# A change to a kernel

A Trainium2 kernel in Tile. Each change is traced through the code before it is run; then its result is given, and at the end why.

## The inputs

From the reference program:

~~~python
D_MODEL = 1024
BATCH = 1
SEQ = 512
DEPTH = 1
CONV_DIM = D_MODEL
CONV_KERNEL = 31
SSM_EXPAND = 2
SSM_DIM = SSM_EXPAND * D_MODEL
SSM_HEAD_DIM = 64
SSM_HEADS = SSM_DIM // SSM_HEAD_DIM
SSM_GROUPS = 4
SSM_STATE = 128
SSM_CONV = 4
SSM_CHUNK = 128
SSM_BC = 2 * SSM_GROUPS * SSM_STATE
FFN_DIM = 2816
FFN_CONV = 3
DN_ALPHA = (2 * DEPTH) ** 0.25
DN_BETA = (8 * DEPTH) ** -0.25
LN_EPS = 1e-5
RMS_EPS = 1e-5
IN_SIZES = (2 * CONV_DIM, SSM_DIM, SSM_DIM + SSM_BC, SSM_HEADS, D_MODEL, D_MODEL)
IN_DIM = sum(IN_SIZES)
DEPTH_2 = 2
N_META = 16
MIX_WIDTH = D_MODEL
ATTN_WIDTH = MIX_WIDTH // 2
CONV_WIDTH = MIX_WIDTH - ATTN_WIDTH
HEAD_DIM = 64
N_Q_HEADS = ATTN_WIDTH // HEAD_DIM
N_KV_HEADS = 2
GROUP = N_Q_HEADS // N_KV_HEADS
KV_WIDTH = N_KV_HEADS * HEAD_DIM
CONV_GROUPS = 8
CONV_K = 3
WINDOW = 128
BLOCK = 128
LEAD_PAD = BLOCK - N_META
ROPE_THETA = 500000.0
ROT_DIM = HEAD_DIM // 4
D_FF = 4 * D_MODEL
IN_WIDTH = ATTN_WIDTH + 2 * KV_WIDTH + 3 * CONV_WIDTH
def setup_inputs(seed=0):
    out = dict(first_inputs(seed))
    for name, value in second_inputs(seed + 1).items():
        if name != "x":
            out[name + "_2"] = value
    return out
def setup_inputs(seed=0):
    import zlib
    import numpy as np
    out = dict(_drawn_inputs(seed))
    spreads = {}
    factors = {'conv_dw_b': 4.177,
     'conv_ln_g': 3.74,
     'conv_ln_b': 7.72,
     'ssm_conv_b': 6.191,
     'ssm_d': 6.994,
     'ssm_norm_w': 3.715,
     'ffn_dw_b': 6.411,
     'sinks_2': 8.0}
    for name, (base, spread) in spreads.items():
        noise = np.random.default_rng([zlib.crc32(name.encode()), seed]).standard_normal(out[name].shape)
        drawn = base * np.exp(spread * noise) if base else spread * noise
        out[name] = __import__('jax').numpy.asarray(drawn.astype(out[name].dtype))
    for name, factor in factors.items():
        out[name] = (out[name] * factor).astype(out[name].dtype)
    return out
~~~

## The kernel

This version passes the check below. Parts that the changes do not touch are left out, as marked.

~~~python
from contextlib import ExitStack
import numpy as np
import concourse.bass as bass
import concourse.tile as tile
from concourse import mybir
from concourse._compat import with_exitstack
F32 = mybir.dt.float32
F32R = mybir.dt.float32r
BF16 = mybir.dt.bfloat16
I32 = mybir.dt.int32
AF = mybir.ActivationFunctionType
ALU = mybir.AluOpType
AX = mybir.AxisListType
PSUM = bass.MemoryType.PSUM
ALPHA = float(2.0 ** 0.25)
SHUF = list(range(8, 16)) + list(range(0, 8)) + list(range(16, 32))
VEC = [
    ("ln_in_g", 0, 8), ("ln_in_b", 0, 8), ("conv_dw_w", 0, 248), ("conv_dw_b", 0, 8),
    ("conv_ln_g", 0, 8), ("conv_ln_b", 0, 8), ("ssm_conv_w", 0, 96), ("ssm_conv_b", 0, 24),
    ("ssm_norm_w", 0, 16), ("ssm_d", 0, 16), ("ssm_dt_bias", 0, 1), ("ssm_a_log", 0, 1),
    ("ln1_g", 0, 8), ("ln1_b", 0, 8), ("ffn_dw_w", 0, 132), ("ffn_dw_b", 0, 44),
    ("ln2_g", 0, 8), ("ln2_b", 0, 8),
# ... lines 23 to 27 left out
VOFF = {}
NV = 0
# ... lines 30 to 32 left out
C_ID, C_ONE, C_MEAN, C_LAST = 0, 128, 256, 384
C_COS, C_SIN = 512, 512 + 528
NC32 = 512 + 2 * 528
B_ID, B_SSD, B_ATT, B_SEL = 0, 128, 640, 1152
# ... lines 37 to 39 left out
SEGX = [(16, 256, 128, 2), (272, 256, 128, 2)]
CH = 16
NBLK = 8 * 72 + 64 + 128 + 64 + 8 * 44 + 22 * 12 + 2 * (8 * 18 + 64 + 8 * 32 + 32 * 8 + 16 * 4)
NCHUNK = (NBLK + CH - 1) // CH
class Weights:
    def __init__(self, g, src, order):
        self.g, self.src, self.order = g, src, order
        self.raw, self.units, self.held = {}, {}, set()
        self.loaded = self.done = 0
    def hold(self, skip, n):
        u = (len(self.order) + 7) // 8 + skip
        assert u >= self.done, (u, self.done)
        self.held |= set(range(u, u + n))
    def _ahead(self, unit):
        g, nc = self.g, self.g.nc
        while self.loaded < min(NCHUNK, unit // 2 + 2):
            c = self.loaded
            r = g.wraw.tile([128, 2, 8, 128], F32, tag="raw", name="raw")
            nc.sync.dma_start(r, self.src[c].rearrange("p (u k m) -> p u k m", u=2, k=8))
            self.raw[c] = r
            self.loaded += 1
        while self.done < min(2 * NCHUNK, unit + AHEAD):
            u = self.done
            if u in self.held:
                hi, lo = (g.A("wheld").rearrange("p a b -> p (a b)")[:, 0:1024]
                          .rearrange("p (k m) -> p k m", k=8) for _ in range(2))
            else:
                hi = g.whi.tile([128, 8, 128], F32R, tag="whi", name="whi")
                lo = g.wlo.tile([128, 8, 128], F32R, tag="wlo", name="wlo")
            r = self.raw[u // 2][:, u % 2]
            g.act_copy(hi, r)
            g.tt(lo, r, hi.bitcast(F32), op=ALU.subtract)
            self.units[u] = (hi, lo)
            self.done += 1
    def take(self, desc):
        n = len(self.order)
        assert n < NBLK
        if n % 8 == 0:
            self._ahead(n // 8)
            self.units.pop(n // 8 - 1, None)
        self.order.append(desc)
        hi, lo = self.units[n // 8]
        return hi[:, n % 8], lo[:, n % 8]
class Gen:
    pass
@with_exitstack
def block_kernel(ctx, tc, xin, meta, wst, wdt, vec, c32, c16, out, order):
# ... lines 87 to 89 left out
    pool = lambda n, b, **k: ctx.enter_context(tc.tile_pool(name=n, bufs=b, **k))
    const = pool("const", 1)
    g.wraw, g.whi, g.wlo = pool("wraw", 2), pool("whi", NW), pool("wlo", NW)
    pa, pf, sm = pool("pa", NA), pool("pf", NF), pool("sm", 6)
    pp = pool("pp", 8, space=PSUM)
    ws = Weights(g, wst, order)
    ctx.enter_context(tc.manual_schedule())
    def A(name, dt=F32R):
        return pa.tile([128, 2, 528], dt, tag="A", name=name)
    def F(name, dt=F32):
        return pf.tile([128, 528], dt, tag="F", name=name)
    def PM(name="pm"):
        return pp.tile([128, 512], F32, tag="p", name=name)
    def PX(name="px"):
        return pp.tile([128, 512], F32, tag="p", name=name)
    def S(shape, name, dt=F32):
        return sm.tile(shape, dt, tag=name, name=name)
    clk = {"pe": 0.0, "dve": 0.0, "act": 0.0}
    free = lambda ap: int(np.prod(ap.shape[1:]))
    def tt(o, a, b, op):
        clk["dve"] += 0.07 + 1.04e-3 * free(o)
        return nc.vector.tensor_tensor(o, a, b, op=op)
    def stt(o, a, c, b, op0, op1):
        clk["dve"] += 0.07 + 1.04e-3 * free(o)
        return nc.vector.scalar_tensor_tensor(o, a, c, b, op0=op0, op1=op1)
    def ts(o, a, c, d, **k):
        clk["dve"] += 0.07 + 0.52e-3 * free(o)
        return nc.vector.tensor_scalar(o, a, c, d, **k)
    def act(o, a, f, **k):
        clk["act"] += 0.2 + 0.833e-3 * free(o)
        return nc.scalar.activation(o, a, f, **k)
    def acopy(o, a):
        clk["act"] += 0.2 + 0.833e-3 * free(o)
        return nc.scalar.copy(o, a)
    def mmul(o, a, b, start, stop):
        n = free(b)
        clk["pe"] += 0.85e-3 * max(n, 64) * 2 if b.dtype == F32 else (0.42e-3 * n if n >= 256 else 0.21)
        r = nc.tensor.matmul(o, a, b, start=start, stop=stop)
        if g.mark:
            MARKS.append((r.ins.name, g.mark))
            g.mark = None
        return r
    def transpose(o, a, i):
        clk["pe"] += 0.11
        return nc.tensor.transpose(o, a, i)
    g.tt, g.act_copy, g.A = tt, acopy, A
    g.mark = None
    def mark(x):
        g.mark = x
    tasks, fill = [], []
    clk["tick"] = 0.0
    def start(gen, rate=None):
        t = [gen, rate, 0.0, 0.0]
        tasks.append(t)
        return t
    def step(t):
        try:
            t[3] = clk["pe"] + (next(t[0]) or 0.0)
            return True
        except StopIteration:
            if t in tasks:
                tasks.remove(t)
            return False
    def finish(t):
        while step(t):
            pass
    def tick():
        dt = clk["pe"] - clk["tick"]
        if dt < 1.2:
            return
        clk["tick"] = clk["pe"]
        clk["dve"] = max(clk["dve"], clk["pe"] - 5.0)
        for t in list(tasks):
            if t[1] is None:
                n = 0
                while clk["dve"] < clk["pe"] + 0.5 and n < 3 and clk["pe"] >= t[3] and step(t):
                    n += 1
                continue
            t[2] = min(t[2] + t[1] * dt, 2.0)
            while t[2] >= 1.0 and clk["pe"] >= t[3]:
                t[2] -= 1.0
                if not step(t):
                    break
        while fill and clk["dve"] < clk["pe"] - 0.5:
            was = clk["dve"]
            if not step(fill[0]):
                fill.pop(0)
            elif clk["dve"] == was:
                break
    cc = const.tile([128, C_COS], F32, tag="cc", name="cc")
    cb16 = const.tile([128, NC16], BF16, tag="cb16", name="cb16")
    vv = const.tile([128, NV], F32, tag="vv", name="vv")
    xr = []
    for i in range(4):
        t = A(f"xr{i}", F32)
        nc.sync.dma_start(t.rearrange("p a b -> p (a b)")[:, 0:1024], xin[i * 128:(i + 1) * 128, :])
        xr.append(t.rearrange("p a b -> p (a b)")[:, 0:1024])
        if i == 0:
            nc.scalar.dma_start(cc, c32[:, 0:C_COS])
            nc.scalar.dma_start(vv, vec)
            nc.scalar.dma_start(cb16, c16)
    ident, ones, mean, last = (cc[:, o:o + 128] for o in (C_ID, C_ONE, C_MEAN, C_LAST))
    identb = cb16[:, B_ID:B_ID + 128]
    mask_ssd = cb16[:, B_SSD:B_SSD + 512]
    mask_att = cb16[:, B_ATT:B_ATT + 512].rearrange("p (r k) -> p r k", r=2)
    sel = cb16[:, B_SEL:B_SEL + 32]
    def V(name, i=0, l=0):
        o = VOFF[name, l] + i
        return vv[:, o:o + 1]
    for name, n in (("conv_dw_w", 248), ("conv_ln_g", 8), ("conv_ln_b", 8), ("ssm_conv_w", 96),
                    ("ssm_conv_b", 24), ("ffn_dw_w", 66), ("ffn_dw_b", 22)):
        o = VOFF[name, 0]
        ts(vv[:, o:o + n], vv[:, o:o + n], 0.5, None, op0=ALU.mult)
    H = V
    def rsqrt(v, p, n):
        y, t = S([128, 4], "rs_y"), S([128, 4], "rs_t")
        y, t = y[:p, :n], t[:p, :n]
        ts(t.bitcast(I32), v.bitcast(I32), 1, None, op0=ALU.logical_shift_right)
        ts(y.bitcast(I32), t.bitcast(I32), -1.0, 1597463007.0, op0=ALU.mult, op1=ALU.add)
        for _ in range(3):
            tt(t, y, y, op=ALU.mult)
            stt(t, t, -0.5, v, op0=ALU.mult, op1=ALU.mult)
            stt(y, t, 1.5, y, op0=ALU.add, op1=ALU.mult)
        return y
    def colsum(acc, tk, nt):
        ps = PX("pcs")
        for j in range(nt):
            mmul(ps[:tk, j:j + 1], acc[:, j * tk:(j + 1) * tk], ones[:, 0:1], start=True, stop=True)
        return ps[:tk, :nt]
    def meansq(acc, tk, nt, width, eps):
        ps = colsum(acc, tk, nt)
        v = S([128, 4], "msv")[:tk, :nt]
        ts(v, ps, 1.0 / width, eps, op0=ALU.mult, op1=ALU.add)
        return v
    def rstd_bcast(acc, tk, nt, width, eps, square=False):
        yield 1.2
        v = meansq(acc, tk, nt, width, eps)
# ... lines 227 to 238 left out
        return ps[:, 0:nt * tk]
    def split(dst, src, lo_src=None):
        acopy(dst[0], src)
        tt(dst[1], src, dst[0].bitcast(F32), op=ALU.subtract)
    def gemm(acts, name, segs, mt, kt0=0):
        pss = [PM() for _ in segs]
        n = len(acts)
        for k in range(n):
            hi, lo = ws.take((name, kt0 + k, mt))
            for p, (c0, cn) in zip(pss, segs):
                mmul(p[:, :cn], hi, acts[k][:, 0, c0:c0 + cn], start=(k == 0), stop=False)
                mmul(p[:, :cn], hi, acts[k][:, 1, c0:c0 + cn], start=False, stop=False)
            for p, (c0, cn) in zip(pss, segs):
                mmul(p[:, :cn], lo, acts[k][:, 0, c0:c0 + cn], start=False, stop=(k == n - 1))
            tick()
        return [p[:, :cn] for p, (c0, cn) in zip(pss, segs)]
    def gemm_ab(acts, name, ms, segs, evac, then=None, kt0=0, first=None, again=False, bank=False):
        n = len(acts)
        blk, pss = {}, {}
# ... lines 258 to 290 left out
        def __init__(self, cn):
            self.t, self.cn, self.n, self.prev = F("sum")[:, :cn], cn, 0, None
        def square(self, x):
            self.flush()
            if self.n == 0:
                act(self.t, x, AF.Square)
            else:
                self.prev = F("sq")[:, :self.cn]
                act(self.prev, x, AF.Square)
            self.n += 1
        def flush(self):
            if self.prev is not None:
                tt(self.t, self.t, self.prev, op=ALU.add)
                self.prev = None
            return self.t
    ALL = [(0, 512)]
    def layer_norm(tiles, seg, cb, acc=None):
        c0, cn, tk, nt = seg
        sl = slice(c0, c0 + cn)
        if acc is None:
            acc = F("lnacc")[:, :cn]
            tt(acc, tiles[0][:, sl], tiles[1][:, sl], op=ALU.add)
            for i in range(2, 8):
                tt(acc, acc, tiles[i][:, sl], op=ALU.add)
                yield
        yield 1.2
        mu = PX("pmu")[:, :cn]
        mmul(mu, mean, acc, start=True, stop=True)
        yield 0.6
        sq = Sum(cn)
        for i in range(8):
            x = tiles[i][:, sl]
            tt(x, x, mu, op=ALU.subtract)
            sq.square(x)
            yield
        sq.flush()
        r = yield from rstd_bcast(sq.t, tk, nt, 1024, 1e-5)
        for i in range(8):
            x = tiles[i][:, sl]
            tt(x, x, r, op=ALU.mult)
            cb(i)
            yield
    def run(gen):
        for _ in gen:
            pass
# ... lines 336 to 353 left out
    xts = []
    for f in range(9):
        if f < 8:
# ... lines 357 to 359 left out
            t = F("xt")[:, 0:512]
            act(t, ps, AF.Identity, scale=V("ln_in_g", f), bias=V("ln_in_b", f))
            xts.append(t)
        if f:
            h_ = hA[f - 1]
            nc.vector.tensor_copy(h_[:, 0, 0:512], xts[f - 1])
            tt(h_[:, 1, 0:512], xts[f - 1], h_[:, 0, 0:512].bitcast(F32), op=ALU.subtract)
    vts, cts = {}, {}
    def conv31():
        for i in range(8):
            while i not in vts:
                yield
            v = vts[i]
            if i % 2 == 0:
                ct = A(f"c{i}", F32)
            c = cts[i] = ct[:, i % 2, 0:512]
            act(c, v, AF.Identity, scale=H("conv_dw_w", i * 31 + 30), bias=V("conv_dw_b", i))
            for j in range(29, -1, -1):
                s = 30 - j
                stt(c[:, s:], v[:, :512 - s], H("conv_dw_w", i * 31 + j), c[:, s:],
                    op0=ALU.mult, op1=ALU.add)
                yield
            del vts[i]
    mark("glu")
    conv = [conv31(), 1.0, 0.0, 0.0]
    for i in range(8):
        pa_, = gemm(hA, "w_in", ALL, i)
        pg_, = gemm(hA, "w_in", ALL, 8 + i)
        if i % 2 == 0:
            v_t = A(f"v{i}", F32)
        v = v_t[:, i % 2, 0:512]
        act(v, pg_, AF.Tanh, scale=0.5)
        stt(v, v, 1.0, pa_, op0=ALU.add, op1=ALU.mult)
        vts[i] = v
        if i == 0:
            fill.append(conv)
    DT = {}
    def time_steps():
        raw = A("wdt", F32).rearrange("p a b -> p (a b)")[:, 0:1024]
        nc.scalar.dma_start(raw, wdt)
        wh, wl = (A(f"wdt{j}").rearrange("p a b -> p (a b)")[:, 0:1024] for j in range(2))
        split((wh, wl), raw)
        ps = PM("pdt")
        for k in range(8):
            sl = slice(k * 128, (k + 1) * 128)
            mmul(ps, wh[:, sl], hA[k][:, 0, 0:512], start=(k == 0), stop=False)
            mmul(ps, wh[:, sl], hA[k][:, 1, 0:512], start=False, stop=False)
            mmul(ps, wl[:, sl], hA[k][:, 0, 0:512], start=False, stop=(k == 7))
        yield
        x = F("dtx")[:, 0:512]
# ... lines 410 to 414 left out
        act(e, e, AF.Exp, scale=-1.0)
# ... lines 416 to 426 left out
        tt(u, u, s, op=ALU.mult)
        ts(x, x, 0.0, None, op0=ALU.max)
        stt(x, u, 2.0, x, op0=ALU.mult, op1=ALU.add)
        ah = S([128, 1], "ahead")
        act(ah, V("ssm_a_log"), AF.Exp)
        ts(s, x, ah, -1.0, op0=ALU.mult, op1=ALU.mult)
        nc.vector.memset(e, 0.0)
        for c in range(4):
            nc.vector.tensor_tensor_scan(u[:, c * 128:(c + 1) * 128], s[:, c * 128:(c + 1) * 128],
                                         e[:, c * 128:(c + 1) * 128], 0.0, op0=ALU.add, op1=ALU.add)
        yield
        ahl = F("ahl", BF16)[:, 0:512]
        nc.vector.memset(ahl[96:128], 0.0)
        for p in range(3):
            q = slice(32 * p, 32 * p + 32)
            if p:
                acopy(s[q], u[q])
            for j in range(p):
                acopy(ahl[q], s[q])
                tt(s[q], s[q], ahl[q], op=ALU.subtract)
            acopy(ahl[q], s[q] if p else u[q])
        acopy(x[32:64], u[32:64])
        yield
        tok = A("tok", F32).rearrange("p a b -> p (a b)")[:, 0:640].rearrange("p (i c h) -> p i c h", i=5, c=4)
        dtT, nacs, dtds, cd, tmp = (tok[:, i] for i in range(5))
        pt = PX("pdt2")
        for c in range(4):
            transpose(pt[:, c * 64:(c + 1) * 64], x[:64, c * 128:(c + 1) * 128], ident[:64, :64])
        pv = pt[:, 0:256].rearrange("p (c h) -> p c h", c=4)
        nc.vector.tensor_copy(dtT, pv[:, :, 0:32])
        ts(nacs, pv[:, :, 32:64], -1.0, None, op0=ALU.mult)
        pl = PX("plast")
        mmul(pl[:, 0:128], last, nacs.rearrange("p c h -> p (c h)"), start=True, stop=True)
        plv = pl[:, 0:128].rearrange("p (c h) -> p c h", c=4)
        act(cd, plv, AF.Exp, scale=-1.0)
        tt(tmp, nacs, plv, op=ALU.subtract)
        act(tmp, tmp, AF.Exp)
        tt(dtds, dtT, tmp, op=ALU.mult)
        DT["t"] = ahl, dtT, nacs, dtds, cd
    XG, YN = {}, {}
    def xbc_tile(m, dst):
        ps, = gemm(hA, "w_in", ALL, 32 + m)
        act(dst, ps, AF.Identity, scale=H("ssm_conv_w", m * 4 + 3), bias=H("ssm_conv_b", m))
        for j in (2, 1, 0):
            s = 3 - j
            stt(dst[:, s:], ps[:, :512 - s], H("ssm_conv_w", m * 4 + j), dst[:, s:],
                op0=ALU.mult, op1=ALU.add)
        th = F("th")[:, 0:512]
        act(th, dst, AF.Tanh)
        stt(dst, th, 1.0, dst, op0=ALU.add, op1=ALU.mult)
    def ssd_in(gr):
        bc = A(f"bc{gr}", F32)
        xbc_tile(16 + gr, bc[:, 0, 0:512])
        xbc_tile(20 + gr, bc[:, 1, 0:512])
        xs = [A(f"x{gr}_{j}", F32) for j in range(2)]
        for j in range(4):
            xbc_tile(4 * gr + j, xs[j // 2][:, j % 2, 0:512])
        XG[gr] = (bc, xs)
    def ssd_core(gr):
        ahl, dtT, nacs, dtds, cd = DT["t"]
# ... lines 487 to 492 left out
        cbs = F("cbs")[:, 0:512]
# ... lines 494 to 497 left out
        btok = F("btok")[:, 0:384]
        acopy(btok, pbt[:, 0:384])
        pend = []
        def flush():
            while pend:
                pend.pop(0)()
        for hf in range(2):
            X = xs_[hf]
# ... lines 506 to 535 left out
            for t in range(2):
# ... lines 537 to 549 left out
                for r in range(2):
# ... lines 551 to 559 left out
                    tt(dec, dec, cbs, op=ALU.mult)
                    def products(t=t, r=r, py=py, dec=dec, e=e, xt=xt, X=X, hf=hf):
                        hc = 64 * (2 * t + r)
                        for c in range(4):
                            sl = slice(c * 128, (c + 1) * 128)
                            mmul(py[64 * r:64 * r + 64, sl], xt[:, c, hc:hc + 64], dec[:, sl],
                                 start=True, stop=True)
                        if r:
                            x_ = X[:, t, 0:512]
                            stt(x_, x_, V("ssm_d", 4 * gr + 2 * hf + t), py, op0=ALU.mult, op1=ALU.add)
                            tt(x_[:, 128:512], x_[:, 128:512], e, op=ALU.add)
# ... lines 571 to 573 left out
    def ssd_gate(gr):
        _, xs_ = XG.pop(gr)
        acc = F("zacc")[:, 0:512]
        for j in range(4):
            ps, = gemm(hA, "w_in", ALL, 16 + 4 * gr + j)
            y = xs_[j // 2][:, j % 2, 0:512]
            th = F("zth")[:, 0:512]
            act(th, ps, AF.Tanh, scale=0.5)
            stt(th, th, 1.0, ps, op0=ALU.add, op1=ALU.mult)
            stt(y, th, 0.5, y, op0=ALU.mult, op1=ALU.mult)
            if j == 0:
                act(acc, y, AF.Square)
            else:
                sq = F("sq")[:, 0:512]
                act(sq, y, AF.Square)
                tt(acc, acc, sq, op=ALU.add)
        return start(ssd_norm(gr, acc, xs_), 0.8)
    def ssd_norm(gr, acc, xs_):
        r = yield from rstd_bcast(acc, 128, 4, 512, 1e-5)
        for j in range(4):
            y = xs_[j // 2][:, j % 2, 0:512]
            stt(y, y, V("ssm_norm_w", 4 * gr + j), r, op0=ALU.mult, op1=ALU.mult)
            yn = A(f"yn{gr}_{j}")
            split((yn[:, 0, 0:512], yn[:, 1, 0:512]), y)
            YN[4 * gr + j] = yn
            yield
    CN = {}
    def conv_norm():
        def cb(i):
            x = cts[i]
            w = F("cw")[:, 0:512]
            act(w, x, AF.Identity, scale=H("conv_ln_g", i), bias=H("conv_ln_b", i))
            act(x, x, AF.Tanh, scale=H("conv_ln_g", i), bias=H("conv_ln_b", i))
            stt(x, x, 1.0, w, op0=ALU.add, op1=ALU.mult)
            CN[i] = A(f"cn{i}")
            split((CN[i][:, 0, 0:512], CN[i][:, 1, 0:512]), x)
            del cts[i]
        yield from layer_norm([cts[i] for i in range(8)], (0, 512, 128, 4), cb)
    gate = {}
    def gate_tile(which, m):
        pg, = gemm(hA, "w_in", ALL, 56 + 8 * which + m)
        if which == 1:
            t = F("gb")[:, 0:512]
        else:
            if m % 2 == 0:
                gate["t"] = A(f"ga{m}", F32)
            t = gate["t"][:, m % 2, 0:512]
        act(t, pg, AF.Tanh, scale=0.5)
        gate[which, m] = t
    part = {}
    def ssm_out(half, m):
        ps, = gemm([YN[8 * half + k] for k in range(8)], "w_ssm_out", ALL, m, kt0=8 * half)
        if half == 0:
            if m % 2 == 0:
                part["t"] = A(f"part{m}", F32)
            part[m] = part["t"][:, m % 2, 0:512]
            acopy(part[m], ps)
        else:
            t = gate.pop((1, m))
            tt(part[m], part[m], ps, op=ALU.add)
            stt(part[m], t, 1.0, part[m], op0=ALU.add, op1=ALU.mult)
    mix = []
    def conv_out(m):
        ps, = gemm([CN[k] for k in range(8)], "w_conv_out", ALL, m)
        t = gate.pop((0, m))
        stt(t, t, 1.0, ps, op0=ALU.add, op1=ALU.mult)
        tt(t, t, part[m], op=ALU.add)
        x = A(f"mix{m}")
        act(x[:, 0, 0:512], t, AF.Copy, scale=0.5)
        stt(x[:, 1, 0:512], t, 0.5, x[:, 0, 0:512].bitcast(F32), op0=ALU.mult, op1=ALU.subtract)
        mix.append(x)
    mark("C0")
    t = start(time_steps(), 0.5)
    step(t)
    ssd_in(0)
    finish(t)
    t = start(ssd_core(0), 0.45)
    mark("C1")
    ssd_in(1)
    finish(t)
    mark("z0")
    ssd_gate(0)
    t = start(ssd_core(1), 0.45)
    mark("C2")
    ssd_in(2)
    finish(t)
# ... lines 660 to 670 left out
    ssd_gate(2)
    mark("C3")
    ssd_in(3)
    t = start(ssd_core(3), 0.45)
    mark("ga")
    for m in range(2, 8):
        gate_tile(0, m)
    finish(t)
    mark("z3")
    n = ssd_gate(3)
    mark("gb01")
    finish(conv)
    gate_tile(1, 0)
    gate_tile(1, 1)
    finish(n)
    t = start(conv_norm(), 0.4)
    mark("ssm1")
    for m in range(8):
        if m < 6:
            gate_tile(1, m + 2)
        ssm_out(1, m)
    finish(t)
    mark("conv_out")
    ws.hold(8, 6)
    for m in range(8):
        conv_out(m)
    RS = {}
# ... lines 698 to 702 left out
        c0, cn = SEG512[si][:2]
# ... lines 704 to 713 left out
    def x_seg(si):
        c0, cn, tk, nt = SEG512[si]
        return 16 + c0, cn, tk, nt
    def ln1(si):
        c0, cn, _, _ = SEG512[si]
        def cb(i):
            x = RS[i][:, 16 + c0:16 + c0 + cn]
            hi, lo = hA[i][:, 0, c0:c0 + cn], hA[i][:, 1, c0:c0 + cn]
            act(hi, x, AF.Identity, scale=V("ln1_g", i), bias=V("ln1_b", i))
            ts(x, x, V("ln1_g", i), V("ln1_b", i), op0=ALU.mult, op1=ALU.add)
            tt(lo, x, hi.bitcast(F32), op=ALU.subtract)
        yield
        yield from layer_norm([RS[i] for i in range(8)], x_seg(si), cb, RS["acc", si])
# ... lines 727 to 731 left out
    def conv3(dst, ps, m):
        act(dst, ps, AF.Identity, scale=V("ffn_dw_w", m * 3 + 2), bias=V("ffn_dw_b", m))
        for j in (1, 0):
            s = 2 - j
            stt(dst[:, s:], ps[:, :512 - s], V("ffn_dw_w", m * 3 + j), dst[:, s:],
                op0=ALU.mult, op1=ALU.add)
# ... lines 738 to 758 left out
    for m in ms[6:]:
        ps, = gemm(hA, "w_ffn_up", ALL, m)
        up_evac(m, 1, ps)
    def pre_tile(i, nxt, sl, sq):
        gain, l, dst = nxt["gain"], nxt["layer"], nxt["acts"]
        x, hi, lo = h[i][:, sl], dst[i][:, 0, sl], dst[i][:, 1, sl]
        act(hi, x, AF.Copy, scale=V(gain, i, l))
        stt(lo, x, V(gain, i, l), hi.bitcast(F32), op0=ALU.mult, op1=ALU.subtract)
        sq.square(x)
    def pre_scale(sq, seg, nxt):
        c0, cn, tk, nt = seg
        sq.flush()
        ps = yield from rstd_bcast(sq.t, tk, nt, 1024, 1e-6, nxt["square"])
        acopy(nxt["rb"][:, c0:c0 + cn], ps)
    def ln2(si):
        c0, cn, tk, nt = x_seg(si)
        seg = SEG528[si]
        sl = slice(seg[0], seg[0] + seg[1])
        sq = Sum(264)
        def cb(i):
            ts(h[i][:, c0:c0 + cn], h[i][:, c0:c0 + cn], V("ln2_g", i), V("ln2_b", i),
               op0=ALU.mult, op1=ALU.add)
            if si == 0:
                nc.sync.dma_start(h[i][:, 0:16], meta[:, i * 16:(i + 1) * 16])
            pre_tile(i, pre, sl, sq)
        yield
        yield from layer_norm(h, (c0, cn, tk, nt), cb, RS["acc", si])
        scales.append(start(pre_scale(sq, seg, pre)))
    def post_pre(fs, sums, segs, si, gain, l, nxt):
        c0, cn, tk, nt = segs[si]
        sl = slice(c0, c0 + cn)
        yield
        sums[si].flush()
        r = yield from rstd_bcast(sums[si].t, tk, nt, 1024, 1e-6)
        sq = Sum(cn)
        for i in range(8):
            f = fs[i][:, sl]
            stt(f, f, V(gain, i, l), r, op0=ALU.mult, op1=ALU.mult)
            tt(h[i][:, sl], h[i][:, sl], f, op=ALU.add)
            if nxt is None:
                (nc.sync if i % 2 else nc.scalar).dma_start(out[i, :, c0 - 16:c0 - 16 + cn], h[i][:, sl])
            else:
                pre_tile(i, nxt, sl, sq)
            yield
        if nxt is not None:
            scales.append(start(pre_scale(sq, segs[si], nxt)))
    def normed(ys, gain, l, seg, dst):
        c0, cn, tk, nt = seg
        sl = slice(c0, c0 + cn)
        sq = Sum(cn)
        for i in range(4):
            sq.square(ys[i][:, sl])
# ... lines 811 to 818 left out
    def attention(l, Q, KH, KL, vt, vm, ys, norm, norms, pace):
        def unit(b, i):
            if b == 0:
                q0, nq, k0, nk, j0 = 0, 16, 0, 16, 128
            elif b == 1:
                q0, nq, k0, nk, j0 = 16, 128, 0, 144, 112
            else:
                q0, nq, k0, nk, j0 = 16 + 128 * (b - 1), 128, 16 + 128 * (b - 2), 256, 0
            ps = PX("psc")[:nq, 0:2 * nk].rearrange("p (r k) -> p r k", r=2)
            q = Q[i]
            for j, (a, kk) in enumerate(((0, KH), (1, KH), (0, KL))):
                mmul(ps, q[:, a, q0:q0 + nq], kk[:, :, k0:k0 + nk], start=(j == 0), stop=False)
            mmul(ps, identb[:, :nq], mask_att[:, :, j0:j0 + nk], start=False, stop=True)
            so = VOFF["sinks", l] + 2 * i
            sk = vv[:nq, so:so + 2]
            st = S([128, 6, 2], "att")
            m, nm, es, sm_, den = (st[:nq, j, :] for j in range(5))
            nc.vector.tensor_reduce(m, ps, axis=AX.X, op=ALU.max)
            stt(m, m, 0.125, sk, op0=ALU.mult, op1=ALU.max)
            ts(nm, m, -1.0, None, op0=ALU.mult)
            tt(es, sk, m, op=ALU.subtract)
            p = F("p")[:nq, 0:2 * nk].rearrange("p (r k) -> p r k", r=2)
            for r in range(2):
                act(p[:, r, :], ps[:, r, :], AF.Exp, scale=0.125, bias=nm[:, r:r + 1],
                    accum_out=sm_[:, r:r + 1])
            act(es, es, AF.Exp)
            yield 2.0
            tt(den, sm_, es, op=ALU.add)
            nc.vector.reciprocal(den, den)
            for r in range(2):
                ts(p[:, r, :], p[:, r, :], den[:, r:r + 1], None, op0=ALU.mult)
            yield 2.0
            if b < 2:
                kbs = [(0, 16, vm)] + ([(16, 128, vt[:, 0, :])] if b else [])
            else:
                kbs = [(0, 128, vt[:, b - 2, :]), (128, 128, vt[:, b - 1, :])]
            pt = PX("ppt")
            pT = F("pT")[:, 0:512]
            for j, (o, n, _) in enumerate(kbs):
                for r in range(2):
                    c = (2 * j + r) * 128
                    transpose(pt[:n, c:c + nq], p[:, r, o:o + n], ident[:nq, :nq])
            v3 = lambda t, j, n: t[:n, 256 * j:256 * j + 256].rearrange("p (r q) -> p r q", r=2)[:, :, :nq]
            if b < 2:
                for j, (o, n, _) in enumerate(kbs):
                    acopy(v3(pT, j, n), v3(pt, j, n))
            else:
                acopy(pT, pt)
            yield 1.5
            po = PX("po")
            for j, (o, n, v) in enumerate(kbs):
                for r in range(2):
                    mmul(po[64 * r:64 * r + 64, :nq], v[:n, 64 * r:64 * r + 64],
                         pT[:n, (2 * j + r) * 128:(2 * j + r) * 128 + nq],
                         start=(j == 0), stop=(j == len(kbs) - 1))
            acopy(ys[i][:, q0:q0 + nq], po[:, :nq])
        live = []
        for b in range(0 if l == 0 else 1, 5):
            for i in range(4):
                live.append(start(unit(b, i), 1.0))
                step(live[-1])
                yield 2.5 if b == 0 else pace
                if (b, i) == (3, 0):
                    for t in live[:-1]:
                        finish(t)
                    norms.append(start(norm(0)))
        for t in live:
            finish(t)
        norms.append(start(norm(1)))
    def operand(gain, layer, square):
        return {"gain": gain, "layer": layer, "square": square,
                "acts": [A(f"pre{i}") for i in range(8)], "rb": F("rb")}
# ... lines 891 to 896 left out
    def begin_ln2():
        h.extend(RS[i] for i in range(8))
        pend.append(start(ln2(0)))
    ws.hold(22, 4)
    gemm_ab(ff, "w_ffn_down", range(4, 8), SEG512, residual, begin_ln2, again=True)
    pend.append(start(ln2(1)))
    S528 = [(0, 264), (264, 264)]
    for l in range(2):
        psegs = SEG528 if l == 0 else SEGX
        gsegs = [(c0, cn) for (c0, cn, _, _) in psegs]
        one = S528 if l == 0 else [(16, 512)]
        w_in, w_out, w_up, w_down = (f"{n}{l}" for n in ("w_in_2_", "w_out_2_", "w_up_2_", "w_down_2_"))
        trig = A("trig", F32)
        nc.sync.dma_start(trig.rearrange("p a b -> p (a b)"), c32[:, C_COS:C_COS + 1056])
        cos, sin = trig[:, 0, :], trig[:, 1, :]
        acts, rb = pre["acts"], pre["rb"]
        qkv = {}
        def proj(dst, p, c0, cn):
            tt(dst[:, c0:c0 + cn], p, rb[:, c0:c0 + cn], op=ALU.mult)
        def rope(x, sl):
            sw = F("rsw")
            nc.vector.stream_shuffle(sw[:, sl], x[:, sl], SHUF)
            tt(x[:, sl], x[:, sl], cos[:, sl], op=ALU.mult)
            tt(sw[:, sl], sw[:, sl], sin[:, sl], op=ALU.mult)
            tt(x[:, sl], x[:, sl], sw[:, sl], op=ALU.add)
        KV = {}
        def qkv_done(m):
            x = qkv.pop(m)
            if m == 4:
                rope(x, slice(0, 528))
                KH, KL = KV["k"] = A("KH"), A("KL")
                for K in (KH, KL):
                    nc.vector.memset(K[64:128, 0, :].bitcast(F32), 0.0)
                    nc.vector.memset(K[0:64, 1, :].bitcast(F32), 0.0)
                for r in range(2):
                    ro = slice(64 * r, 64 * r + 64)
                    split((KH[ro, r, :], KL[ro, r, :]), x[ro])
            elif m == 5:
                vt = F("vt")[:, 0:512].rearrange("p (b d) -> p b d", b=4)
                vm = const.tile([16, 128], F32, tag="vm", name="vm")
                KV["v"] = vt, vm
                pt = PX("pvt")
                for b in range(4):
# ... lines 940 to 951 left out
        def qkv_evac(m, si, ps):
            wait.append((m, si, ps))
            if m == 4:
                return
            if m == 5:
                finish(scales.pop(0))
            for m, si, ps in wait:
# ... lines 959 to 961 left out
                if si == 1:
                    qkv_done(m)
            del wait[:]
        mark(f"w_in{l}")
        finish(pend.pop(0))
# ... lines 967 to 980 left out
        sl = slice(one[0][0], 528)
# ... lines 982 to 1006 left out
        def out_evac(m, si, ps):
            c0, cn = gsegs[si]
            acopy(o[m][:, c0:c0 + cn], ps)
            sums[si].square(ps)
# ... lines 1011 to 1017 left out
        acts, rb = pre["acts"], pre["rb"]
# ... lines 1019 to 1024 left out
            def up_evac2(m, si, ps):
                c0, cn = gsegs[si]
                if m not in r2:
                    r2[m] = A(f"r2_{m}")
                x = r2[m]
                t = F("relu")[:, :cn]
                act(t, ps, AF.Relu)
                act(x[:, 0, c0:c0 + cn], t, AF.Square)
                tt(t, t, t, op=ALU.mult)
                tt(x[:, 1, c0:c0 + cn], t, x[:, 0, c0:c0 + cn].bitcast(F32), op=ALU.subtract)
# ... lines 1035 to 1042 left out
            def down_evac(m, si, ps):
                c0, cn = gsegs[si]
                fm = f[m][:, c0:c0 + cn]
                if half == 0:
                    acopy(fm, ps)
                else:
                    tt(fm, fm, ps, op=ALU.add)
                    tt(fm, fm, rb[:, c0:c0 + cn], op=ALU.mult)
                    fsums[si].square(fm)
# ... lines 1052 to 1060 left out
        if l == 0:
            ws.hold(16, 4)
        post = lambda si: pend.append(start(post_pre(f, fsums, psegs, si, "mlp_post_g", l, pre)))
        gemm_ab(ra, w_down, range(4, 8), gsegs, down_evac, lambda: post(0), kt0=16, again=True)
        post(1)
    while pend:
        finish(pend.pop(0))
    assert len(order) == NBLK, (len(order), NBLK)
MARKS = []
NA, NF, NW, AHEAD = 34, 12, 2, 2
def _constants():
    import ml_dtypes
    c = np.zeros((128, NC32), np.float32)
    c[:, C_ID:C_ID + 128] = np.eye(128)
    c[:, C_ONE:C_ONE + 128] = 1.0
    c[:, C_MEAN:C_MEAN + 128] = 1.0 / 1024
    c[127, C_LAST:C_LAST + 128] = 1.0
    pos = np.arange(528, dtype=np.float32)
    inv = np.power(np.float32(500000.0), -np.arange(0, 16, 2, dtype=np.float32) / np.float32(16))
    ang = (pos[:, None] * inv[None, :]).astype(np.float32)
    cos, sin = np.cos(ang).T, np.sin(ang).T
    c[:, C_COS:C_COS + 528] = 1.0
    for r in (0, 64):
        c[r:r + 8, C_COS:C_COS + 528] = cos
        c[r + 8:r + 16, C_COS:C_COS + 528] = cos
        c[r:r + 8, C_SIN:C_SIN + 528] = -sin
        c[r + 8:r + 16, C_SIN:C_SIN + 528] = sin
    b = np.zeros((128, NC16), np.float32)
    b[:, B_ID:B_ID + 128] = np.eye(128)
    s = np.arange(128)
    m = np.where(s[:, None] <= s[None, :], 0.0, -1e30)
    b[:, B_SSD:B_SSD + 512] = np.tile(m, (1, 4))
    for p in range(96):
        b[p, B_SEL + p % 32] = 1.0
    j = np.arange(256)
    m = np.where((j[None, :] <= s[:, None] + 128) & (j[None, :] > s[:, None]), 0.0, -1e30)
    b[:, B_ATT:B_ATT + 512] = np.tile(m, (1, 2))
    return c, b.astype(ml_dtypes.bfloat16)
_PERM = np.concatenate([np.r_[64 * i:64 * i + 64, 64 * (4 + i):64 * (4 + i) + 64] for i in range(4)])
def _vectors(inp):
    v = np.zeros((128, NV), np.float32)
    def put(name, l, a):
        v[:, VOFF[name, l]:VOFF[name, l] + a.shape[1]] = a
# ... lines 1104 to 1113 left out
    for n in ("ssm_dt_bias", "ssm_a_log"):
        put(n, 0, np.tile(inp[n][0], 4)[:, None])
# ... lines 1116 to 1122 left out
    return v
def _stream(inp, order):
    mats = {"w_conv_out": inp["w_conv_out"][0], "w_ssm_out": inp["w_ssm_out"][0],
            "w_o": inp["w_o"][0], "w_ffn_up": inp["w_ffn_up"][0], "w_ffn_down": inp["w_ffn_down"][0]}
# ... lines 1127 to 1139 left out
def _build():
    import concourse.bacc as _bacc
    nc = _bacc.Bacc("TRN2", target_bir_lowering=False, num_devices=1)
    shapes = [("xin", (512, 1024), F32), ("meta", (128, 128), F32), ("wst", (NCHUNK, 128, CH * 128), F32),
              ("wdt", (128, 1024), F32), ("vec", (128, NV), F32), ("c32", (128, NC32), F32),
              ("c16", (128, NC16), BF16)]
    args = [nc.dram_tensor(n, s, d, kind="ExternalInput").ap() for n, s, d in shapes]
    args.append(nc.dram_tensor("out", (8, 128, 512), F32, kind="ExternalOutput").ap())
    order = []
    with tile.TileContext(nc) as tc:
        block_kernel(tc, *args, order)
    return nc, order
def kernel(**inputs):
    from concourse.bass_utils import run_bass_kernel_spmd as _run
    inp = {k: np.asarray(v) for k, v in inputs.items()}
    nc, order = _build()
    c32, c16 = _constants()
    wd = inp["w_in"][0][:, 7168:7200].reshape(8, 128, 32).transpose(1, 0, 2)
    arrays = {
# ... lines 1159 to 1161 left out
        "wdt": np.ascontiguousarray(np.tile(wd, (1, 1, 4)).reshape(128, 1024)),
# ... lines 1163 to 1168 left out
~~~

## The check

Each version is built for the chip and then run in the instruction-level simulator with its race detector on. The run must end, and the outputs must be finite and agree with the reference within bounds. A version can fail by a data race, a semaphore race, a deadlock, NaN or inf, wrong values, a read of memory that it has not written, or a refusal by the build. The simulator fills memory that was never written with NaN and refuses most reads of bytes that still belong to an earlier tile. Tile gives a tile its slot at its first write; tiles of one tag take their slots in the order in which the code first writes them, while other ready work may be reordered; a deadlock over slots is found when the kernel is built. The race detector takes semaphore waits and drains, with what follows from them, as order. Queue order serves between TensorE's matmuls and transposes, except in the row-tile case below; on another engine it does not order a compute instruction's write after an earlier compute instruction's read, whatever the distance. It also counts as data races, when nothing orders them, two engines on one PSUM bank and 32-partition quadrant, reads included; two matmuls from different row tiles of one tiling mode into one bank and quadrant; and two Pool instructions in which different Q7 cores both read or both write the same 16 partitions, the cores being counted from each operand's start partition. A wait on an engine's compute instruction covers its earlier compute instructions. Most reads of SBUF or PSUM bytes last written under another tensor's name are refused, padding included.

## Change 1, to the kernel above

~~~diff
--- before.py
+++ after.py
@@ -55,7 +55,7 @@
         while self.loaded < min(NCHUNK, unit // 2 + 2):
             c = self.loaded
             r = g.wraw.tile([128, 2, 8, 128], F32, tag="raw", name="raw")
-            nc.sync.dma_start(r, self.src[c].rearrange("p (u k m) -> p u k m", u=2, k=8))
+            g.dma(nc.sync, r, self.src[c].rearrange("p (u k m) -> p u k m", u=2, k=8))
             self.raw[c] = r
             self.loaded += 1
         while self.done < min(2 * NCHUNK, unit + AHEAD):
@@ -75,7 +75,8 @@
         n = len(self.order)
         assert n < NBLK
         if n % 8 == 0:
-            self._ahead(n // 8)
+            with self.g.tc.high_priority(offset=PRIO):
+                self._ahead(n // 8)
             self.units.pop(n // 8 - 1, None)
         self.order.append(desc)
         hi, lo = self.units[n // 8]
@@ -90,104 +91,82 @@
     pool = lambda n, b, **k: ctx.enter_context(tc.tile_pool(name=n, bufs=b, **k))
     const = pool("const", 1)
     g.wraw, g.whi, g.wlo = pool("wraw", 2), pool("whi", NW), pool("wlo", NW)
-    pa, pf, sm = pool("pa", NA), pool("pf", NF), pool("sm", 6)
-    pp = pool("pp", 8, space=PSUM)
+    pa, sm = pool("pa", NA), pool("sm", 6)
+    pfs = {t: pool(t, n) for t, n in NF.items()}
+    pm, px = pool("pm", NP, space=PSUM), pool("px", 8 - NP, space=PSUM)
     ws = Weights(g, wst, order)
-    ctx.enter_context(tc.manual_schedule())
     def A(name, dt=F32R):
-        return pa.tile([128, 2, 528], dt, tag="A", name=name)
+        return new(pa, [128, 2, 528], dt, "A", name)
     def F(name, dt=F32):
-        return pf.tile([128, 528], dt, tag="F", name=name)
+        tag = FTAG.get(name, "Fe")
+        return new(pfs[tag], [128, 528], dt, tag, name)
     def PM(name="pm"):
-        return pp.tile([128, 512], F32, tag="p", name=name)
+        return new(pm, [128, 512], F32, "mm", name)
     def PX(name="px"):
-        return pp.tile([128, 512], F32, tag="p", name=name)
+        return new(px, [128, 512], F32, "px", name)
     def S(shape, name, dt=F32):
         return sm.tile(shape, dt, tag=name, name=name)
-    clk = {"pe": 0.0, "dve": 0.0, "act": 0.0}
-    free = lambda ap: int(np.prod(ap.shape[1:]))
+    DEP = mybir.DependencyInfo(mybir.DependencyClass.NoSync, mybir.DependencyReason.DATA)
+    tags, taken, last_in = {}, set(), {}
+    def new(pool_, shape, dt, tag, name):
+        t = pool_.tile(shape, dt, tag=tag, name=name)
+        tags[t.tensor.name] = tag
+        return t
+    def first(r, o):
+        n = o.tensor.name
+        if n in tags and n not in taken:
+            taken.add(n)
+            tag = tags[n]
+            if tag in last_in:
+                tc.add_manual_dep(r.ins, last_in[tag], DEP, reason="slot order")
+            last_in[tag] = r.ins.name
+        return r
     def tt(o, a, b, op):
-        clk["dve"] += 0.07 + 1.04e-3 * free(o)
-        return nc.vector.tensor_tensor(o, a, b, op=op)
+        return first(nc.vector.tensor_tensor(o, a, b, op=op), o)
     def stt(o, a, c, b, op0, op1):
-        clk["dve"] += 0.07 + 1.04e-3 * free(o)
-        return nc.vector.scalar_tensor_tensor(o, a, c, b, op0=op0, op1=op1)
+        return first(nc.vector.scalar_tensor_tensor(o, a, c, b, op0=op0, op1=op1), o)
     def ts(o, a, c, d, **k):
-        clk["dve"] += 0.07 + 0.52e-3 * free(o)
-        return nc.vector.tensor_scalar(o, a, c, d, **k)
+        return first(nc.vector.tensor_scalar(o, a, c, d, **k), o)
     def act(o, a, f, **k):
-        clk["act"] += 0.2 + 0.833e-3 * free(o)
-        return nc.scalar.activation(o, a, f, **k)
+        return first(nc.scalar.activation(o, a, f, **k), o)
     def acopy(o, a):
-        clk["act"] += 0.2 + 0.833e-3 * free(o)
-        return nc.scalar.copy(o, a)
+        return first(nc.scalar.copy(o, a), o)
     def mmul(o, a, b, start, stop):
-        n = free(b)
-        clk["pe"] += 0.85e-3 * max(n, 64) * 2 if b.dtype == F32 else (0.42e-3 * n if n >= 256 else 0.21)
-        r = nc.tensor.matmul(o, a, b, start=start, stop=stop)
+        r = first(nc.tensor.matmul(o, a, b, start=start, stop=stop), o)
         if g.mark:
             MARKS.append((r.ins.name, g.mark))
             g.mark = None
         return r
     def transpose(o, a, i):
-        clk["pe"] += 0.11
-        return nc.tensor.transpose(o, a, i)
+        return first(nc.tensor.transpose(o, a, i), o)
+    def dma(q, o, a):
+        return first(q.dma_start(o, a), o)
+    def memset(o, v):
+        return first(nc.vector.memset(o, v), o)
+    g.dma = dma
     g.tt, g.act_copy, g.A = tt, acopy, A
     g.mark = None
     def mark(x):
         g.mark = x
-    tasks, fill = [], []
-    clk["tick"] = 0.0
     def start(gen, rate=None):
-        t = [gen, rate, 0.0, 0.0]
-        tasks.append(t)
-        return t
-    def step(t):
-        try:
-            t[3] = clk["pe"] + (next(t[0]) or 0.0)
-            return True
-        except StopIteration:
-            if t in tasks:
-                tasks.remove(t)
-            return False
+        for _ in gen:
+            pass
     def finish(t):
-        while step(t):
-            pass
+        pass
     def tick():
-        dt = clk["pe"] - clk["tick"]
-        if dt < 1.2:
-            return
-        clk["tick"] = clk["pe"]
-        clk["dve"] = max(clk["dve"], clk["pe"] - 5.0)
-        for t in list(tasks):
-            if t[1] is None:
-                n = 0
-                while clk["dve"] < clk["pe"] + 0.5 and n < 3 and clk["pe"] >= t[3] and step(t):
-                    n += 1
-                continue
-            t[2] = min(t[2] + t[1] * dt, 2.0)
-            while t[2] >= 1.0 and clk["pe"] >= t[3]:
-                t[2] -= 1.0
-                if not step(t):
-                    break
-        while fill and clk["dve"] < clk["pe"] - 0.5:
-            was = clk["dve"]
-            if not step(fill[0]):
-                fill.pop(0)
-            elif clk["dve"] == was:
-                break
+        pass
     cc = const.tile([128, C_COS], F32, tag="cc", name="cc")
     cb16 = const.tile([128, NC16], BF16, tag="cb16", name="cb16")
     vv = const.tile([128, NV], F32, tag="vv", name="vv")
     xr = []
     for i in range(4):
         t = A(f"xr{i}", F32)
-        nc.sync.dma_start(t.rearrange("p a b -> p (a b)")[:, 0:1024], xin[i * 128:(i + 1) * 128, :])
+        dma(nc.sync, t.rearrange("p a b -> p (a b)")[:, 0:1024], xin[i * 128:(i + 1) * 128, :])
         xr.append(t.rearrange("p a b -> p (a b)")[:, 0:1024])
         if i == 0:
-            nc.scalar.dma_start(cc, c32[:, 0:C_COS])
-            nc.scalar.dma_start(vv, vec)
-            nc.scalar.dma_start(cb16, c16)
+            dma(nc.scalar, cc, c32[:, 0:C_COS])
+            dma(nc.scalar, vv, vec)
+            dma(nc.scalar, cb16, c16)
     ident, ones, mean, last = (cc[:, o:o + 128] for o in (C_ID, C_ONE, C_MEAN, C_LAST))
     identb = cb16[:, B_ID:B_ID + 128]
     mask_ssd = cb16[:, B_SSD:B_SSD + 512]
@@ -362,26 +341,20 @@
             xts.append(t)
         if f:
             h_ = hA[f - 1]
-            nc.vector.tensor_copy(h_[:, 0, 0:512], xts[f - 1])
+            first(nc.vector.tensor_copy(h_[:, 0, 0:512], xts[f - 1]), h_)
             tt(h_[:, 1, 0:512], xts[f - 1], h_[:, 0, 0:512].bitcast(F32), op=ALU.subtract)
     vts, cts = {}, {}
-    def conv31():
-        for i in range(8):
-            while i not in vts:
-                yield
-            v = vts[i]
-            if i % 2 == 0:
-                ct = A(f"c{i}", F32)
-            c = cts[i] = ct[:, i % 2, 0:512]
-            act(c, v, AF.Identity, scale=H("conv_dw_w", i * 31 + 30), bias=V("conv_dw_b", i))
+    def conv31(i):
+        v = vts[i]
+        if i % 2 == 0:
+            cts["t"] = A(f"c{i}", F32)
+        c = cts[i] = cts["t"][:, i % 2, 0:512]
+        act(c, v, AF.Identity, scale=H("conv_dw_w", i * 31 + 30), bias=V("conv_dw_b", i))
+        with tc.high_priority(offset=-CONV):
             for j in range(29, -1, -1):
                 s = 30 - j
                 stt(c[:, s:], v[:, :512 - s], H("conv_dw_w", i * 31 + j), c[:, s:],
                     op0=ALU.mult, op1=ALU.add)
-                yield
-            del vts[i]
-    mark("glu")
-    conv = [conv31(), 1.0, 0.0, 0.0]
     for i in range(8):
         pa_, = gemm(hA, "w_in", ALL, i)
         pg_, = gemm(hA, "w_in", ALL, 8 + i)
@@ -391,12 +364,11 @@
         act(v, pg_, AF.Tanh, scale=0.5)
         stt(v, v, 1.0, pa_, op0=ALU.add, op1=ALU.mult)
         vts[i] = v
-        if i == 0:
-            fill.append(conv)
+        conv31(i)
     DT = {}
     def time_steps():
         raw = A("wdt", F32).rearrange("p a b -> p (a b)")[:, 0:1024]
-        nc.scalar.dma_start(raw, wdt)
+        dma(nc.scalar, raw, wdt)
         wh, wl = (A(f"wdt{j}").rearrange("p a b -> p (a b)")[:, 0:1024] for j in range(2))
         split((wh, wl), raw)
         ps = PM("pdt")
@@ -430,13 +402,13 @@
         ah = S([128, 1], "ahead")
         act(ah, V("ssm_a_log"), AF.Exp)
         ts(s, x, ah, -1.0, op0=ALU.mult, op1=ALU.mult)
-        nc.vector.memset(e, 0.0)
+        memset(e, 0.0)
         for c in range(4):
             nc.vector.tensor_tensor_scan(u[:, c * 128:(c + 1) * 128], s[:, c * 128:(c + 1) * 128],
                                          e[:, c * 128:(c + 1) * 128], 0.0, op0=ALU.add, op1=ALU.add)
         yield
         ahl = F("ahl", BF16)[:, 0:512]
-        nc.vector.memset(ahl[96:128], 0.0)
+        memset(ahl[96:128], 0.0)
         for p in range(3):
             q = slice(32 * p, 32 * p + 32)
             if p:
@@ -453,7 +425,7 @@
         for c in range(4):
             transpose(pt[:, c * 64:(c + 1) * 64], x[:64, c * 128:(c + 1) * 128], ident[:64, :64])
         pv = pt[:, 0:256].rearrange("p (c h) -> p c h", c=4)
-        nc.vector.tensor_copy(dtT, pv[:, :, 0:32])
+        first(nc.vector.tensor_copy(dtT, pv[:, :, 0:32]), dtT)
         ts(nacs, pv[:, :, 32:64], -1.0, None, op0=ALU.mult)
         pl = PX("plast")
         mmul(pl[:, 0:128], last, nacs.rearrange("p c h -> p (c h)"), start=True, stop=True)
@@ -643,8 +615,7 @@
         stt(x[:, 1, 0:512], t, 0.5, x[:, 0, 0:512].bitcast(F32), op0=ALU.mult, op1=ALU.subtract)
         mix.append(x)
     mark("C0")
-    t = start(time_steps(), 0.5)
-    step(t)
+    start(time_steps())
     ssd_in(0)
     finish(t)
     t = start(ssd_core(0), 0.45)
@@ -679,7 +650,6 @@
     mark("z3")
     n = ssd_gate(3)
     mark("gb01")
-    finish(conv)
     gate_tile(1, 0)
     gate_tile(1, 1)
     finish(n)
@@ -779,7 +749,7 @@
             ts(h[i][:, c0:c0 + cn], h[i][:, c0:c0 + cn], V("ln2_g", i), V("ln2_b", i),
                op0=ALU.mult, op1=ALU.add)
             if si == 0:
-                nc.sync.dma_start(h[i][:, 0:16], meta[:, i * 16:(i + 1) * 16])
+                dma(nc.sync, h[i][:, 0:16], meta[:, i * 16:(i + 1) * 16])
             pre_tile(i, pre, sl, sq)
         yield
         yield from layer_norm(h, (c0, cn, tk, nt), cb, RS["acc", si])
@@ -796,7 +766,7 @@
             stt(f, f, V(gain, i, l), r, op0=ALU.mult, op1=ALU.mult)
             tt(h[i][:, sl], h[i][:, sl], f, op=ALU.add)
             if nxt is None:
-                (nc.sync if i % 2 else nc.scalar).dma_start(out[i, :, c0 - 16:c0 - 16 + cn], h[i][:, sl])
+                dma(nc.sync if i % 2 else nc.scalar, out[i, :, c0 - 16:c0 - 16 + cn], h[i][:, sl])
             else:
                 pre_tile(i, nxt, sl, sq)
             yield
@@ -876,7 +846,6 @@
         for b in range(0 if l == 0 else 1, 5):
             for i in range(4):
                 live.append(start(unit(b, i), 1.0))
-                step(live[-1])
                 yield 2.5 if b == 0 else pace
                 if (b, i) == (3, 0):
                     for t in live[:-1]:
@@ -907,7 +876,7 @@
         one = S528 if l == 0 else [(16, 512)]
         w_in, w_out, w_up, w_down = (f"{n}{l}" for n in ("w_in_2_", "w_out_2_", "w_up_2_", "w_down_2_"))
         trig = A("trig", F32)
-        nc.sync.dma_start(trig.rearrange("p a b -> p (a b)"), c32[:, C_COS:C_COS + 1056])
+        dma(nc.sync, trig.rearrange("p a b -> p (a b)"), c32[:, C_COS:C_COS + 1056])
         cos, sin = trig[:, 0, :], trig[:, 1, :]
         acts, rb = pre["acts"], pre["rb"]
         qkv = {}
@@ -915,7 +884,7 @@
             tt(dst[:, c0:c0 + cn], p, rb[:, c0:c0 + cn], op=ALU.mult)
         def rope(x, sl):
             sw = F("rsw")
-            nc.vector.stream_shuffle(sw[:, sl], x[:, sl], SHUF)
+            first(nc.vector.stream_shuffle(sw[:, sl], x[:, sl], SHUF), sw)
             tt(x[:, sl], x[:, sl], cos[:, sl], op=ALU.mult)
             tt(sw[:, sl], sw[:, sl], sin[:, sl], op=ALU.mult)
             tt(x[:, sl], x[:, sl], sw[:, sl], op=ALU.add)
@@ -926,8 +895,8 @@
                 rope(x, slice(0, 528))
                 KH, KL = KV["k"] = A("KH"), A("KL")
                 for K in (KH, KL):
-                    nc.vector.memset(K[64:128, 0, :].bitcast(F32), 0.0)
-                    nc.vector.memset(K[0:64, 1, :].bitcast(F32), 0.0)
+                    memset(K[64:128, 0, :].bitcast(F32), 0.0)
+                    memset(K[0:64, 1, :].bitcast(F32), 0.0)
                 for r in range(2):
                     ro = slice(64 * r, 64 * r + 64)
                     split((KH[ro, r, :], KL[ro, r, :]), x[ro])
@@ -1067,7 +1036,10 @@
         finish(pend.pop(0))
     assert len(order) == NBLK, (len(order), NBLK)
 MARKS = []
-NA, NF, NW, AHEAD = 34, 12, 2, 2
+NA, NW, AHEAD, NP, PRIO, CONV = 34, 2, 2, 4, 400, 3000
+NF = {"Fe": 4, "Fc": 4, "Fs": 4}
+FTAG = {n: "Fc" for n in ("sum", "sq", "diag", "racc", "lnacc", "rb", "cw")}
+FTAG.update({n: "Fs" for n in ("cbs", "btok", "e", "dec", "p", "pT", "vt", "ahl")})
 def _constants():
     import ml_dtypes
     c = np.zeros((128, NC32), np.float32)
~~~

### Trace

1. Hunks in order.
- `_ahead`: the raw weight load goes through `g.dma`; tag "raw", 2 slots.
- `take`: `_ahead` runs under `tc.high_priority(offset=PRIO)`; uses `self.g.tc`.
- Pools: `pf` (12 slots, tag "F") becomes Fe, Fc, Fs with 4 slots each. `pp` (8 banks, tag "p") becomes `pm` (tag "mm", 4 banks) and `px` (tag "px", 4 banks). `manual_schedule` is removed. `new` and `first` chain the first writes of a tag with NoSync edges. `start` runs a generator to its end; `finish` and `tick` do nothing.
- Input and constant loads go through `dma`.
- Split of `hA`: the copy is wrapped in `first`.
- `conv31(i)` is a plain call after each `v`; the 30 `stt` get low priority; `cts["t"]` holds the A tile.
- `time_steps`: `dma`, `memset(e)`, `memset(ahl[96:128])`, wrapped `dtT` copy; it is traced whole before `ssd_in(0)`.
- `finish(conv)` and `step(live[-1])` are removed.
- `ln2`, `post_pre`, `trig`, `rope`, `qkv_done`: wrappers only.
- Constants: NP 4, PRIO 400, CONV 3000, NF, FTAG.

2. Space. SBUF: 3 × 4 F slots replace 12 of the same shape, so nothing grows. PSUM: 4 + 4 = 8 banks of [128, 512] fp32, 2 KiB per partition each. Both totals equal the old ones.

3. `self.g.tc`: lines 87 to 89, where `g` is set up, are left out. The diff does not add `g.tc`, and the verdict does not rest on it. `cts["t"]` is never indexed by `conv_norm`, which uses `cts[i] for i in range(8)`; closed. `start` returns None, and `finish(None)` is `pass`, so `finish(scales.pop(0))` is harmless.

4. The rule for slots. A tile takes a slot at its first write and keeps it until its last accessor is done. First writes of one tag follow the traced order, which `first` records with `tc.add_manual_dep`. A fifth live tile in a tag of 4 is a deadlock if the release of the earlier four depends on that fifth tile or on a later tile of the tag. The printed names not in FTAG fall to Fe: xt, dtx, th, zacc, zth, gb, rsw, relu.

5. Fe, "xt". Trip f writes `xts[f]` and reads `xts[f-1]` into `hA[f-1]`. The release of xt0 needs only an A slot, so xt4 can take it. Closed.

6. Fe, `time_steps`. "dtx" is printed. The names of `e`, `u` and `s` are in left-out lines 410 to 426, so no count is formed there.

7. Fe, "gb". Traced order after `ssd_gate(3)`: `gate_tile(1, 0)` writes gb0 and `gate_tile(1, 1)` writes gb1. `conv_norm` is then traced whole; its printed tiles are lnacc, cw (Fc), A tiles and pmu. The loop follows: m=0 writes gb2, then `ssm_out(1, 0)` pops gb0 and reads it last in `stt(part[m], t, 1.0, part[m], ...)`. m=1 writes gb3 and frees gb1. m=5 writes gb7 and frees gb5. At most 3 gb are needed at once. Does gb(m+2) wait on something later? With 4 slots gb4 needs gb0 released, which happens at m=0, before m=2 in trace order. Closed.

8. Fe, `ssd_gate`. zacc lives through four trips and `rstd_bcast`; zth is freed in each trip. Two are needed, which fits.

9. Fs in attention: vt lives through all units, and each unit needs p and pT. With `start` running each unit whole, that is 3 of 4. Fs in `ssd_core`: ahl lives through all four groups, and cbs and btok through one group. That leaves one slot for both "e" and "dec". The printed `products` closure binds `dec=dec, e=e`; its matmuls read `dec` and, under `if r:`, `tt(x_[:, 128:512], x_[:, 128:512], e, op=ALU.add)` reads `e`. `tt(dec, dec, cbs, op=ALU.mult)` is printed in the `r` loop, so cbs and dec are live together.

10. Count for group 0, hf=0, t=0. ahl is handed to every `ssd_core` by `ahl, dtT, nacs, dtds, cd = DT["t"]`; its readers are left out, but the tuple serves groups 0 to 3, so slot 1 is held. cbs is read by every `tt(dec, dec, cbs)` up to hf=1, t=1, r=1: slot 2. `e` is bound as a default at r=0 and read at r=1 after `py` holds both halves, which needs the dec of r=0 and of r=1. The dec is slot 3 at least. `e` is bound before `products` runs. If e is first written before dec of r=1, it holds slot 4 until the r=1 products end. btok, written by `acopy(btok, pbt[:, 0:384])` before the `hf` loop, is then the fifth. Its readers are left out. It is created outside `for hf in range(2)`, one B tile per group, while `X = xs_[hf]` changes per half, so it has to serve both halves. During hf=0 the live set is then ahl, cbs, btok, e, dec: five tiles in four slots.

11. Does an order escape this? ahl, cbs and btok are first written in that order and hold three slots until hf=1 or later. The fourth goes to whichever of e and dec is written first. If e: dec waits for a slot; e is released only by the add under `if r:`, which follows the `stt` on `x_` that reads `py`, and `py` needs dec. That is a cycle. If dec(r=0) comes first, e follows it; the deferral through `pend` and `flush` matters then. If e is written before dec(r=1), the cycle is the same. If e is written after dec(r=1), dec(r=1) must be released first; this is possible only through its matmuls, which do not need e. The allocation lines 537 to 559 are left out. FTAG lists "e" and "dec" as F names in this group, and `e=e` exists already when r=0 is bound, which points to creation in the `t` loop before the r loop. Reuse of cbs, btok or ahl slots cannot help, since their hf=1 work comes after later first writes of the same tag.

12. PSUM. `gemm` takes one mm bank per segment; the GLU trip holds `pa_` and `pg_`, 2 of 4. `qkv_evac` keeps `ps` in `wait` for m=4 until m=5, which may fill the 4 banks; `gemm_ab` is left out. Attention uses psc, ppt, po in sequence. No printed cycle here.

13. A tag, 34 slots. The c tiles are now first written inside the GLU loop: hA 8, v 4, c 4. `time_steps` adds raw, wdt0, wdt1, tok. `conv_norm` traced whole creates 8 cn tiles while hA 8, YN 8, part 4, ga 4 and c 4 are live: 28, with c tiles released pairwise as cn grows, peak near 28 + 8 − 3 = 33. Held weight tiles come later. This is tight but below 34 on the printed lines.

14. Data order. Tile derives semaphores from accesses in traced order. `conv31(i)` reads `v` after its write, and `time_steps` needs `hA`, which is written before it. No arithmetic changes. `manual_schedule` fixed the order only; no explicit waits go with it.

15. Weighing. Races and value faults find no support in the printed lines. The split pools together with forced first-write order give a slot cycle: Fs in `ssd_core` first, then mm in `qkv_evac` and the A tag as further candidates. Such a cycle is found at build, ahead of any simulation. The forecast is a deadlock over slots.

Verdict before the run: it deadlocks (chance of passing: 10 in 100).

### Result

The version deadlocked.

~~~text
DeadlockException: Deadlock detected!
Tile dec_1358 (needed by I-1359, InstActivation from kernel.py::131) is waiting for a slot of tag 'Fs' of pool 'Fs' (bufs=4); all of that tag's slots are held by ahl_1050, btok_1314, cbs_1308, e_1347.
Tile pm_1679 (needed by I-1686, InstMatmult from kernel.py::135) is waiting for a slot of tag 'mm' of pool 'pm' (bufs=4); all of that tag's slots are held by pm_1529, pm_1567, pm_1605, pm_1643.
Tile whi_1718 (needed by I-1720, InstTensorCopy from kernel.py::133) is waiting for a slot of tag 'whi' (without tag= or offset=, a tile's tag is its name) of pool 'whi' (bufs=2); all of that tag's slots are held by whi_1644, whi_1682.
Tile raw_1827 (needed by I-1828, InstDMACopy from kernel.py::143) is waiting for a slot of tag 'raw' (without tag= or offset=, a tile's tag is its name) of pool 'wraw' (bufs=2); all of that tag's slots are held by raw_1680, raw_1755.
If the tiles on a line above must be live at the same time, raise bufs= for their tag or give some of them another tag.
  line 1127, in kernel: nc, order = _build()
  line 1121, in _build: with tile.TileContext(nc) as tc:
~~~

## Trying a fix

Step 10 found it: ahl_1050, btok_1314, cbs_1308 and e_1347 hold all four Fs slots, and dec_1358 is the fifth live tile. Sharing the twelve slots cures this.

~~~diff
--- before.py
+++ after.py
@@ -93,5 +93,5 @@
     g.wraw, g.whi, g.wlo = pool("wraw", 2), pool("whi", NW), pool("wlo", NW)
     pa, sm = pool("pa", NA), pool("sm", 6)
-    pfs = {t: pool(t, n) for t, n in NF.items()}
+    pf = pool("pf", NF)
     pm, px = pool("pm", NP, space=PSUM), pool("px", 8 - NP, space=PSUM)
     ws = Weights(g, wst, order)
@@ -99,6 +99,5 @@
         return new(pa, [128, 2, 528], dt, "A", name)
     def F(name, dt=F32):
-        tag = FTAG.get(name, "Fe")
-        return new(pfs[tag], [128, 528], dt, tag, name)
+        return new(pf, [128, 528], dt, "F", name)
     def PM(name="pm"):
         return new(pm, [128, 512], F32, "mm", name)
@@ -1038,7 +1037,5 @@
 MARKS = []
 NA, NW, AHEAD, NP, PRIO, CONV = 34, 2, 2, 4, 400, 3000
-NF = {"Fe": 4, "Fc": 4, "Fs": 4}
-FTAG = {n: "Fc" for n in ("sum", "sq", "diag", "racc", "lnacc", "rb", "cw")}
-FTAG.update({n: "Fs" for n in ("cbs", "btok", "e", "dec", "p", "pT", "vt", "ahl")})
+NF = 12
 def _constants():
     import ml_dtypes
~~~

Whole-traced generators likely need at most seven F tiles in `ssd_core`, even with two e and two dec, and about seven near `post_pre`, so twelve shared slots suffice. SBUF use stays the same, and `first` still chains the slot order. The likely remaining risk is a hidden count: four mm banks in the partly unseen `gemm_ab` and `qkv_evac`, four px banks, or the 34 A slots with held weights. Chance of passing: 58 in 100.

The patched version passed the check.

The pass confirms that twelve shared slots cure the stall; the patched version was not run on a chip. The patch gives up the split of the F tiles into three pools; the PSUM split, `first` and Tile's own ordering stay. The seven live F tiles of the forecast are a guess at left-out lines (`fsums` and `gemm_ab` among them) that no run tested.

## Why change 1 failed

The rule comes from the check: a tile takes its slot at its first write, in code order within its tag, and here it keeps it until its last access. A set of tiles that must be live together therefore needs at least that many slots in its own tag; free slots of another tag do not help. Before the change, all F tiles drew on one tag of 12 slots. The mm, whi and raw waits were likely consequences of the same stall, as they are gone once the F tiles share their slots.

On a chip. The build stops while the instructions are being ordered, so no program exists and nothing reaches a chip.

The trace in hindsight. Steps 10 and 11 decided it, and they hold on the order that matters. Both rested on left-out lines: the readers of `ahl` and `btok`, and where `e` is created. The message settles that order: the e tile holds a slot while the dec tile waits, the cycle that step 11 names. It does not say which `r` that `dec` belongs to. It also settles step 3's doubt about `self.g.tc`, since the build got as far as scheduling.

The list of `conv_norm`'s printed tiles in step 7 omits `sum` and `sq` (Fc) and `pcs`; none is an Fe tile, so the count there stands.

The further candidates of step 15 did not stand as faults of their own: the patched version keeps `NP` at 4, `NA` at 34 and `AHEAD` at 2, and it passes. Steps 6, 12 and 13 rested partly on left-out code. The pass bears out the last two for these counts, but tests no pool of four F slots.

To carry over. When one shared pool tag is split into several small ones, count for each new tag at every first write: that tile, plus every earlier tile of the tag whose last access depends on it or on a later tile of the tag. That count must not exceed `bufs`.
